# A change to a kernel

A Trainium2 kernel in Tile. Each change is traced through the code before it is run; then its result is given, and at the end why.

## The inputs

From the reference program:

~~~python
D_MODEL = 1024
BATCH = 1
SEQ = 256
DEPTH = 1
HEAD_DIM = 64
N_Q_HEADS = 8
N_KV_HEADS = 2
Q_PER_KV = N_Q_HEADS // N_KV_HEADS
ATTN_WIDTH = N_Q_HEADS * HEAD_DIM
KV_WIDTH = N_KV_HEADS * HEAD_DIM
WINDOW = 128
ATTN_BLOCK = WINDOW
ROPE_THETA = 10000.0
CONV_WIDTH = D_MODEL - ATTN_WIDTH
CONV_K = 3
IN_PROJ_WIDTH = ATTN_WIDTH + 2 * KV_WIDTH + 3 * CONV_WIDTH
SPLITS = (ATTN_WIDTH, ATTN_WIDTH + KV_WIDTH, ATTN_WIDTH + 2 * KV_WIDTH,
          ATTN_WIDTH + 2 * KV_WIDTH + CONV_WIDTH, ATTN_WIDTH + 2 * KV_WIDTH + 2 * CONV_WIDTH)
PEER_HEADS = 8
PEER_KEYS = 128
PEER_EXPERTS = PEER_KEYS * PEER_KEYS
PEER_TOPK = 16
PEER_QDIM = 256
PEER_HALF = PEER_QDIM // 2
PEER_CHUNK = 128
N_MOD = 6
EPS = 1e-6
NEG = -1e30
N_META = 16
S5_WIDTH = D_MODEL // 2
S5_GROUP = 16
S5_GROUPS = S5_WIDTH // S5_GROUP
S5_STATE = 64
DT_MIN = 1e-3
DT_MAX = 1e-1
M_HEADS = 4
M_DK = D_MODEL // 8
M_DV = D_MODEL // 4
M_QK_WIDTH = M_HEADS * M_DK
M_V_WIDTH = M_HEADS * M_DV
M_CHUNK = 64
def setup_inputs(seed=0):
    out = dict(first_inputs(seed))
    for name, value in second_inputs(seed + 1).items():
        if name != "x":
            out[name + "_2"] = value
    return out
def setup_inputs(seed=0):
    import zlib
    import numpy as np
    out = dict(_drawn_inputs(seed))
    spreads = {}
    factors = {'norm1_g': 6.857,
     'q_norm_g': 8.0,
     'k_norm_g': 8.0,
     'sinks': 64.0,
     'attn_out_g': 8.0,
     'conv_out_g': 8.0,
     'norm2_g': 8.0,
     'peer_wq': 3.906,
     'peer_subkeys': 3.933,
     'peer_u': 4.337,
     'peer_v': 3.873,
     'qk_conv_b_2': 8.0,
     's5_lambda_re_2': 64.0,
     's5_lambda_im_2': 58.248,
     's5_log_dt_2': 60.952,
     's5_b_re_2': 64.0,
     's5_b_im_2': 64.0,
     's5_c_re_2': 64.0,
     's5_c_im_2': 64.0,
     'm_norm_g_2': 7.803,
     'ln1_b_2': 2.681,
     'b_up_2': 4.607,
     'ln2_b_2': 2.759}
    for name, (base, spread) in spreads.items():
        noise = np.random.default_rng([zlib.crc32(name.encode()), seed]).standard_normal(out[name].shape)
        drawn = base * np.exp(spread * noise) if base else spread * noise
        out[name] = __import__('jax').numpy.asarray(drawn.astype(out[name].dtype))
    for name, factor in factors.items():
        out[name] = (out[name] * factor).astype(out[name].dtype)
    return out
~~~

## The kernel

This version passes the check below. Parts that the changes do not touch are left out, as marked.

~~~python
from collections import deque
from contextlib import ExitStack
import concourse.bass as bass
import concourse.tile as tile
from concourse import mybir
F32 = mybir.dt.float32
F32R = mybir.dt.float32r
F16 = mybir.dt.float16
I32 = mybir.dt.int32
U32 = mybir.dt.uint32
AF = mybir.ActivationFunctionType
ALU = mybir.AluOpType
AX = mybir.AxisListType
PSUM = bass.MemoryType.PSUM
# ... lines 15 to 25 left out
HEAD_ORDER = [0, 4, 1, 5, 2, 6, 3, 7]
VEC = {}
_n = 0
for _name, _w in (
    ("ada_b", 48), ("norm1_g", 8), ("norm2_g", 8), ("attn_g", 4), ("conv_g", 4),
    ("conv_w", 12), ("ln0_g", 8), ("ln0_b", 8), ("b_u", 4), ("b_q", 4), ("b_k", 4), ("b_v", 8),
# ... lines 32 to 37 left out
NVEC = _n
ROW = {}
_n = 0
for _name, _w in (("qkg", 640), ("sinks", 8), ("mask0", 128), ("mask1", 256)):
    ROW[_name] = (_n, _w)
# ... lines 43 to 49 stand in the diff
DRAIN_AT = 4
LEAD = 2
EARLY = (127,)
QKV_LOADS = ((), (2,), (), (2, 4), (2,), (4,), (2,), ())
# ... lines 54 to 60 stand in the diff
TP = 4
LEAD_DVE = ((), (1, 3))
# ... lines 63 to 72 stand in the diff
NC = sum(n * w for _, n, w in CAND)
class K:
    def __init__(self, ctx, tc, a, out, tap=None):
        self.tc, self.nc, self.a, self.out = tc, tc.nc, a, out
        self.tap = tap or (lambda name, ap: None)
        p = lambda name, bufs=1, **kw: ctx.enter_context(tc.tile_pool(name=name, bufs=bufs, **kw))
# ... lines 79 to 96 left out
    def over(self, side, name, **kw):
        self.stacks[side].close()
        return self.stacks[side].enter_context(self.tc.tile_pool(name=name, bufs=1, side=side, **kw))
# ... lines 100 to 104 left out
    def bank(self, name="bk"):
        return self.ps.tile([128, 512], F32, tag="b", name=name, bufs=4)
# ... lines 107 to 110 left out
    def sums(self, name):
        return [[self.single(name) for _ in range(2)] for _ in range(2)]
    def pair(self, name, n):
        x = self.rr.tile([128, 16 * K1], F32R, tag="rr", name=name)
        w = n if n % 32 == 0 else K1
        x = x[:, 0:16 * w].rearrange("p (z k t) -> p z k t", z=2, k=8)
        return x[:, 0, :, 0:n], x[:, 1, :, 0:n]
# ... lines 118 to 123 left out
    def named(self, name, n, half=0):
        if name not in self.areas:
            self.areas[name] = self.area(n, half)
        return self.areas[name]
# ... lines 128 to 137 left out
    def vec(self, name, i=0, n=1):
        o, _ = VEC[name]
        return self.vecs[:, o + i:o + i + n]
    def row(self, name, i=0, n=None):
# ... lines 142 to 145 left out
    def load(self, src, name="raw", n=1024, ring=None):
        if ring:
            t = ring[0]
            ring.rotate(-1)
        else:
            t = self.load_tile(name)
        self.issue(t[:, 0:n], src)
        return t
# ... lines 154 to 170 left out
        self.last_lo = x
        return hi, lo
    def stream(self, src, n=1024, ring=None, o=0):
        return self.split_tile(self.load(src, n=n, ring=ring), n, o)
    def split_into(self, hi, lo, x, act=False):
        if act:
            self.nc.scalar.activation(out=hi, in_=x, func=AF.Copy)
        else:
            self.nc.vector.tensor_copy(out=hi, in_=x)
        return self.nc.vector.tensor_tensor(out=lo, in0=x, in1=hi.bitcast(F32), op=ALU.subtract)
    def mm3(self, out, w, x, first, last, before=None):
        mm = self.nc.tensor.matmul
        i = mm(out, lhsT=w[0], rhs=x[0], start=first, stop=False)
        if before is not None:
            self.after(i, before)
        mm(out, lhsT=w[0], rhs=x[1], start=False, stop=False)
        return mm(out, lhsT=w[1], rhs=x[0], start=False, stop=last)
    def after(self, x, y):
        self.tc.add_manual_dep(x.ins, y.ins.name, mybir.DependencyInfo(
            mybir.DependencyClass.NoSync, mybir.DependencyReason.DATA), reason="order")
# ... lines 191 to 203 left out
    def rms_scale(self, ssq, n, width, eps):
        v = self.work(20, "rs_v", 3)[:, 0:n]
        self.nc.vector.tensor_scalar(
            out=v, in0=ssq, scalar1=1.0 / width, scalar2=eps, op0=ALU.mult, op1=ALU.add
        )
        return self.rsqrt(v)
# ... lines 210 to 218 left out
    def transposed(self, xn, k):
        if k % 2 == 0:
            self.tp = self.bank("tp")
        b = self.tp[:, (k % 2) * 256:(k % 2) * 256 + 256]
        for t in range(2):
            self.nc.tensor.transpose(
                b[:, t * 128:t * 128 + 128], xn[:, t, k * 128:k * 128 + 128], self.ident
            )
        return b
    def lead_in(self, xn, scale, bias, hi, lo, f, tiles, m=0):
        nc = self.nc
        w = [x.rearrange("p (k f) -> p k f", k=8) for x in tiles]
        banks = [self.single("lead") for _ in w]
        for t in range(2):
            o = m + 128 * t
            c = slice(o if t else 0, o + 128)
            for k in range(8):
                if k % TP == 0:
                    tp = self.bank("tp")
                    for i in range(TP):
                        nc.tensor.transpose(
                            tp[:, i * 128:i * 128 + 128], xn[:, t, (k + i) * 128:(k + i) * 128 + 128], self.ident
                        )
                b = tp[:, (k % TP) * 128:(k % TP) * 128 + 128]
                y, z, u = f[:, k, o:o + 128], scale[:, k:k + 1], bias[:, k:k + 1]
                if k % 4 in LEAD_DVE[t]:
                    nc.vector.tensor_scalar(out=y, in0=b, scalar1=z, scalar2=u, op0=ALU.mult, op1=ALU.add)
                else:
                    x = nc.scalar.activation(out=y, in_=b, func=AF.Identity, scale=z, bias=u)
# ... lines 248 to 251 left out
        c = slice(m, m + 256)
        for k in range(8):
            x = self.split_into(hi[:, k, c], lo[:, k, c], f[:, k, c])
# ... lines 255 to 257 left out
    def setup(self):
# ... lines 259 to 264 left out
        self.x1 = self.area(2048, 1).rearrange("p (t d) -> p t d", t=2)
# ... lines 266 to 270 left out
        nc.sync.dma_start(out=self.x1, in_=a["x"].rearrange("(t p) d -> p t d", p=128))
# ... lines 272 to 275 left out
    def silu_row(self, row):
        nc = self.nc
        nc.sync.dma_start(out=row, in_=self.a["c"].to_broadcast([128, 1024]))
        nc.scalar.activation(out=row, in_=row, func=AF.Silu)
        self.c_row = row
    def silu_row_at_once(self, row):
        nc, b = self.nc, self.wide("c_row")
        nc.sync.dma_start(out=row[0:1], in_=self.a["c"])
        for h in range(2):
            nc.tensor.matmul(
                b[:, h, :], lhsT=self.ones[0:1, :], rhs=row[0:1, 512 * h:512 * h + 512], start=True, stop=True
# ... lines 287 to 305 stand in the diff
        nc.vector.tensor_tensor(
            out=cols, in0=self.ada[:, 8 * m:8 * m + 8], in1=self.vec("ada_b", 8 * m, 8), op=ALU.add
        )
        for h in range(2):
            b = self.bank("ada_g")
# ... lines 311 to 317 left out
            nc.scalar.activation(out=g[:, h * 512:h * 512 + 512], in_=b, func=AF.Copy)
    def modulation(self, m, norm, name, k=0, n=8):
        nc, s = self.nc, slice(k, k + n)
# ... lines 321 to 326 left out
        sc, sh = self.mod
        i = 8 * m + k
        nc.vector.tensor_tensor(out=sh[:, s], in0=self.ada[:, i:i + n], in1=self.vec("ada_b", i, n), op=ALU.add)
        if n == 1:
            nc.vector.scalar_tensor_tensor(
                out=sc[:, s], in0=self.ada[:, i + 8:i + 9], scalar=self.mod1[:, s], in1=self.vec(norm, k),
                op0=ALU.add, op1=ALU.mult,
            )
        else:
            nc.vector.tensor_tensor(out=sc[:, s], in0=self.ada[:, i + 8:i + 8 + n], in1=self.mod1[:, s], op=ALU.add)
            nc.vector.tensor_tensor(out=sc[:, s], in0=sc[:, s], in1=self.vec(norm, k, n), op=ALU.mult)
        return sc, sh
    def rms_square(self, x, t, i, ssq, dve=False):
        junk = self.named("junk", 1024)[:, i * 256:i * 256 + 256]
        x, s = x[:, t, i * 256:i * 256 + 256], ssq[:, 4 * t + i:4 * t + i + 1]
        if dve:
            self.nc.vector.scalar_tensor_tensor(
                out=junk, in0=x, scalar=1.0, in1=x, op0=ALU.mult, op1=ALU.mult, accum_out=s
            )
        else:
            self.nc.scalar.activation(out=junk, in_=x, func=AF.Square, accum_out=s)
    def rms_rows(self, x, t, ssq, xn):
        nc = self.nc
        s = self.work(20, "rs_s", 3)[:, 0:1]
        nc.vector.tensor_reduce(out=s, in_=ssq[:, 4 * t:4 * t + 4], axis=AX.X, op=ALU.add)
        r = self.rms_scale(s, 1, 1024.0, 1e-6)
        s = 512 * t
        if t:
            self.hold(nc.vector.tensor_scalar(
# ... lines 356 to 362 stand in the diff
            for i in range(5):
# ... lines 364 to 373 stand in the diff
                    s = slice(i * 256 - 256, i * 256)
                    (nc.vector if t else ADD0(nc)).tensor_tensor(
                        out=self.x1[:, t, s], in0=us.pop(i - 1), in1=self.x1[:, t, s], op=ALU.add
                    )
                    quarter(t, i - 1)
            row(t)
# ... lines 380 to 401 left out
    def sin_cos(self, ang, tmp, sin, cos):
# ... lines 403 to 405 left out
        nc.scalar.activation(out=cos, in_=tmp, func=AF.Sin, scale=-1.0, bias=self.half_pi)
    def first_block(self):
        nc, a = self.nc, self.a
        self.rows = self.area(NROW, 1)
# ... lines 410 to 416 stand in the diff
        xn = self.named("xn", 2048).rearrange("p (t d) -> p t d", t=2)
        for t in range(2):
            for i in range(4):
                self.rms_square(self.x1, t, i, ssq[0])
            self.rms_rows(self.x1, t, ssq[0], xn)
        ws = {}
        for k in range(8):
            for per in QKV_LOADS[k]:
                i = ws.setdefault(per, [])
                i.append(self.qkv_load(len(i), per))
            for m in range(2):
                self.ada_col(m, k, self.ring)
            sc, sh = self.modulation(0, "norm1_g", "mod1", k, 1)
            nc.scalar.activation(
# ... lines 431 to 437 stand in the diff
                self.qkv_tile(kw, ws[4][k // 4], k // 4, 4)
        self.tap("h1hi", self.h1)
        self.issue(self.rows, a["rows"])
        self.in_order = False
# ... lines 442 to 448 stand in the diff
        wo = [[w[:, 0, :], w[:, 1, :]] for w in (self.wide("wo"), self.wide("wo"))]
        def term(i, k0):
            self.aux_steps()
            self.pops(POPS[12 + i + 4 - k0])
            return [z[:, k0 + i, :] for z in self.mg], self.stream(a["sA"][18 + k0 + i], ring=self.wring)
        self.sum_rows(wo, 4, lambda i: term(i, 4), held=0)
        part = self.named("qk_qr", 2560, 1)[:, 0:2048].rearrange("p (t d) -> p t d", t=2)
        for t in range(2):
            for h in range(2):
                nc.scalar.activation(
                    out=part[:, t, h * 512:h * 512 + 512], in_=wo[t][h], func=AF.Copy, scale=self.rc[:, t:t + 1]
                )
# ... lines 461 to 476 stand in the diff
        self.tap("x1", self.x1)
        self.h2 = self.pair("h2", 256)
        self.in_order = True
        self.lead = self.lead_in(
            xn, sc2, shift2, *self.h2, self.h1, [self.load(a["sA"][26 + i], ring=self.wring) for i in range(LEAD)]
        )
        self.tap("h2hi", self.h2[0].bitcast(F32))
    def qkv_load(self, i, per):
        n = i if per == 2 else 4 + i
        w = self.load_tile() if n < 3 else self.st.tile([128, W], F32R, tag="hi", name="raw_hi", bufs=3)[:, 0:1024].bitcast(F32)
        self.issue(w, self.a["sA"][n])
        return w.rearrange("p (k f) -> p k f", k=per)
    def qkv_tile(self, out, w, i, per):
        for kk in range(per):
            k = per * i + kk
            for t in range(2):
                self.last = self.nc.tensor.matmul(
                    out[:, t, 0:1024 // per], lhsT=self.h1[:, k, t * 128:t * 128 + 128], rhs=w[:, kk, :],
                    start=k == 0, stop=k == 7,
                )
    def aux_steps(self):
        for _ in range(self.aux_n.pop(0) if self.aux_n else len(self.aux)):
            if self.aux:
                self.ada_col(*self.aux.pop(0))
    def conv_branch(self):
        nc = self.nc
        hp = self.area(4 * 258).rearrange("p (c t) -> p c t", c=4)
        y = self.area(1024).rearrange("p (c t) -> p c t", c=4)
        nc.vector.memset(hp[:, :, 0:2], 0.0)
# ... lines 506 to 524 stand in the diff
        self.ssq_b = self.wide("cvq")[:, :, 0]
        for c in range(4):
            b = feat(6 + 3 * c)
            cc = self.f256("cc")
            nc.scalar.activation(out=cc, in_=b, func=AF.Copy)
# ... lines 530 to 533 left out
            nc.scalar.activation(out=cb, in_=b, func=AF.Copy)
            nc.vector.tensor_scalar(
                out=y[:, c, :], in0=hp[:, c, 0:256], scalar1=self.vec("conv_w", c), scalar2=None, op0=ALU.mult
            )
            for j in (1, 2):
                nc.vector.scalar_tensor_tensor(
                    out=y[:, c, :], in0=hp[:, c, j:j + 256], scalar=self.vec("conv_w", 4 * j + c),
# ... lines 541 to 545 left out
        self.mg = self.pair("mg", 256)
        for c in range(4):
            h = self.f256("h_f")
            nc.scalar.activation(out=h, in_=y[:, c, :], func=AF.Copy, scale=self.vec("conv_g", c))
            self.split_into(self.mg[0][:, 4 + c, :], self.mg[1][:, 4 + c, :], h)
        self.rc = self.rms_scale(self.ssq_b, 2, 512.0, 1e-6)
# ... lines 552 to 560 left out
    def attention_parts(self):
        two = lambda n, x: x.rearrange("p (t n) -> p t n", t=2)
        both = self.named("qk_qr", 2560, 1)
        A = self.att = {n: two(n, x) for n, x in (
            ("qk", both[:, 0:1280]), ("qr", both[:, 1280:2560]), ("tmp", self.area(1280, 1)))}
        A["v"] = two("v", self.area(256, 1))
        A["qT"] = self.area(1024, 1).rearrange("p (c n) -> p c n", c=4)
        A["kT"] = self.area(256, 1)
        A["ao"] = two("ao", self.area(1024, 1))
        A["s"] = [self.named(n, 0).rearrange("p (h k) -> p h k", h=8) for n in ("junk", "xn")]
# ... lines 571 to 573 left out
        for n, w in (("ssq", 20), ("den", 16), ("nm", 16), ("es", 16), ("ssq2", 2), ("m", 16)):
            A[n] = self.sm(w, "at_" + n)
        q = lambda fn, *args: self.later(0, fn, *args)
        for t in range(2):
            q(self.at_squares, t)
        q(self.at_rms)
        for t in range(2):
            q(self.at_scale, t)
            q(self.at_rope, t)
        for t in range(2):
            q(self.at_transpose, t)
        for h0 in (0, 4):
            q(self.at_scores, 0, h0)
        q(self.at_max, 0)
        q(self.at_exp, 0)
        for h0 in (0, 2, 4, 6):
            q(self.at_scores, 1, h0)
        q(self.at_max, 1)
        q(self.at_exp, 1)
        q(self.at_weights, 0, 0)
        q(self.at_values, 0)
        q(self.at_weights, 1, 0)
        q(self.at_weights, 1, 1)
# ... lines 597 to 600 left out
    def pops(self, n):
        for _ in range(min(n, len(self.queue))):
            _, fn, args = self.queue.popleft()
            fn(*args)
    def at_squares(self, t):
        nc, A = self.nc, self.att
# ... lines 607 to 609 left out
        nc.vector.tensor_reduce(
            out=A["ssq"][:, t * 10:t * 10 + 10], in_=tmp[:, t, :].rearrange("p (h d) -> p h d", d=64),
            axis=AX.X, op=ALU.add,
        )
    def at_rms(self):
        self.att["r"] = self.rms_scale(self.att["ssq"], 20, 64.0, 1e-6)
    def at_scale(self, t):
        nc, A = self.nc, self.att
        qk, tt = A["qk"], self.nc.vector.tensor_tensor
        rt = A["r"][:, t * 10:t * 10 + 10].unsqueeze(2)
        for x, o, h, h0 in ((self.qb[t], 0, 8, 0), (self.kvb[t][:, 0:128], 512, 2, 8)):
            tt(
                out=qk[:, t, o:o + 64 * h].rearrange("p (h d) -> p h d", d=64),
                in0=x.rearrange("p (h d) -> p h d", d=64), in1=rt[:, h0:h0 + h].to_broadcast([128, h, 64]),
                op=ALU.mult,
            )
        nc.scalar.activation(out=A["v"][:, t, :], in_=self.kvb[t][:, 128:256], func=AF.Copy)
        tt(out=qk[:, t, :], in0=qk[:, t, :], in1=self.row("qkg"), op=ALU.mult)
    def at_rope(self, t):
        A, tt = self.att, self.nc.vector.tensor_tensor
        x, y, z = (A[n][:, t, :].rearrange("p (h s d) -> p h s d", s=2, d=32) for n in ("qk", "qr", "tmp"))
        cos = self.cos[:, t, :].unsqueeze(1).to_broadcast([128, 10, 32])
        sin = self.sin[:, t, :].unsqueeze(1).to_broadcast([128, 10, 32])
        tt(out=y[:, :, 0, :], in0=x[:, :, 0, :], in1=cos, op=ALU.mult)
        tt(out=z[:, :, 0, :], in0=x[:, :, 1, :], in1=sin, op=ALU.mult)
        tt(out=y[:, :, 0, :], in0=y[:, :, 0, :], in1=z[:, :, 0, :], op=ALU.subtract)
        tt(out=y[:, :, 1, :], in0=x[:, :, 1, :], in1=cos, op=ALU.mult)
        tt(out=z[:, :, 1, :], in0=x[:, :, 0, :], in1=sin, op=ALU.mult)
        tt(out=y[:, :, 1, :], in0=y[:, :, 1, :], in1=z[:, :, 1, :], op=ALU.add)
    def at_transpose(self, t):
        nc, A = self.nc, self.att
        b = self.bank("qT")
        for c in range(4):
            nc.tensor.transpose(b[:, c * 128:c * 128 + 128], A["qr"][:, t, c * 128:c * 128 + 128], self.ident)
        nc.scalar.activation(
            out=A["qT"][:, :, t * 128:t * 128 + 128], in_=b.rearrange("p (c n) -> p c n", c=4), func=AF.Copy
        )
        b = self.bank("kT")
        nc.tensor.transpose(b[:, 0:128], A["qr"][:, t, 512:640], self.ident)
        nc.scalar.activation(out=A["kT"][:, t * 128:t * 128 + 128], in_=b[:, 0:128], func=AF.Copy)
    def at_scores(self, n, h0):
        nc, A = self.nc, self.att
        kw = 128 * (n + 1)
        per = 512 // kw
# ... lines 654 to 662 stand in the diff
            out=A["s"][n][:, h0:h0 + per, :], in0=b.rearrange("p (h k) -> p h k", h=per), scalar=0.125,
            in1=mask.unsqueeze(1).to_broadcast([128, per, kw]), op0=ALU.mult, op1=ALU.add,
        )
    def at_max(self, n):
        nc, A = self.nc, self.att
        c8 = slice(8 * n, 8 * n + 8)
        m8 = A["m"][:, c8]
        nc.vector.tensor_reduce(out=m8, in_=A["s"][n], axis=AX.X, op=ALU.max)
        nc.vector.tensor_tensor(out=m8, in0=m8, in1=self.row("sinks"), op=ALU.max)
        nc.vector.tensor_scalar(out=A["nm"][:, c8], in0=m8, scalar1=-1.0, scalar2=None, op0=ALU.mult)
        nc.vector.tensor_tensor(out=A["es"][:, c8], in0=self.row("sinks"), in1=m8, op=ALU.subtract)
    def at_exp(self, n):
        nc, A = self.nc, self.att
        c8 = slice(8 * n, 8 * n + 8)
        den, es, s = A["den"], A["es"], A["s"][n]
        nc.scalar.activation(out=es[:, c8], in_=es[:, c8], func=AF.Exp)
        for h in range(8):
            i = 8 * n + h
            nc.scalar.activation(
                out=s[:, h, :], in_=s[:, h, :], func=AF.Exp, bias=A["nm"][:, i:i + 1], accum_out=den[:, i:i + 1]
# ... lines 683 to 685 left out
    def at_weights(self, n, j):
        nc, A = self.nc, self.att
        for h0 in (0, 4):
            b = self.bank("eT")
            for h in range(4):
                nc.tensor.transpose(
                    b[:, h * 128:h * 128 + 128], A["s"][n][:, h0 + h, j * 128:j * 128 + 128], self.ident
                )
            nc.scalar.activation(
                out=A["eT"][n][:, j, h0:h0 + 4, :], in_=b.rearrange("p (h q) -> p h q", h=4), func=AF.Copy
            )
    def at_values(self, n):
# ... lines 698 to 704 stand in the diff
                    start=j == 0, stop=j == n,
                )
        ao = A["ao"][:, n, :]
        nc.vector.tensor_tensor(
            out=ao.rearrange("p (h d) -> p h d", d=64), in0=ob.rearrange("p (h d) -> p h d", d=64),
            in1=A["den"][:, 8 * n:8 * n + 8].unsqueeze(2).to_broadcast([128, 8, 64]), op=ALU.mult,
        )
        nc.scalar.activation(
            out=A["tmp"][:, n, 0:512], in_=ao, func=AF.Square, accum_out=A["ssq2"][:, n:n + 1]
        )
# ... lines 715 to 724 stand in the diff
        for n in range(2):
            nc.tensor.transpose(b[:, n * 128:n * 128 + 128], ao[:, n, c * 128:c * 128 + 128], self.ident)
        h = self.f256("h_f")
        nc.scalar.activation(out=h, in_=b[:, 0:256], func=AF.Copy, scale=self.vec("attn_g", c))
        self.split_into(self.mg[0][:, c, :], self.mg[1][:, c, :], h)
    def later(self, cost, fn, *args):
        self.queue.append((cost, fn, args))
# ... lines 732 to 737 left out
    def drain(self):
        while self.queue:
            _, fn, args = self.queue.popleft()
            fn(*args)
    def routing(self):
        nc, a = self.nc, self.a
        hi, lo = self.h2
# ... lines 745 to 748 left out
        sc = ar(4096).rearrange("p (t n k) -> p t n k", t=2, n=16)
        rt = self.rt = {"sc": sc}
# ... lines 751 to 761 left out
        for n0 in range(0, 16, 4):
            qs = []
            for n in range(n0, n0 + 4):
                if n < LEAD:
                    b = self.lead[n]
                else:
                    w = [x.rearrange("p (k f) -> p k f", k=8) for x in self.stream(a["sA"][26 + n])]
                    b = self.bank("pq")
                    for k in range(8):
                        self.mm3(b[:, 0:256], [x[:, k, :] for x in w], [hi[:, k, :], lo[:, k, :]], k == 0, k == 7)
                q = self.f256("peer_q")
                nc.scalar.activation(out=q, in_=b[:, 0:256], func=AF.Copy)
                qs.append(q)
                self.pump(1.3)
            for t in range(2):
                b = self.bank("psc")
# ... lines 778 to 782 left out
                nc.scalar.activation(
                    out=sc[:, t, n0:n0 + 4, :], in_=b.rearrange("p (n k) -> p n k", n=4), func=AF.Copy
                )
            for t in range(2):
                for n in range(n0, n0 + 4):
                    self.later(1.0, self.top16, sc[:, t, n, :], rt["vals"][:, t, n, :], rt["idu"][:, t, n, :], 128)
        self.in_order = False
        self.tap("sc", sc)
        for t in range(2):
            self.later(1.0, self.candidates, t)
# ... lines 793 to 927 left out
    def expert_out(self, j):
        nc = self.nc
        v = self.stream(self.a["v"][j])
# ... lines 931 to 933 left out
        nc.scalar.activation(out=whi, in_=w, func=AF.Copy)
        nc.vector.tensor_tensor(out=wlo, in0=w, in1=whi.bitcast(F32), op=ALU.subtract)
        return (whi, wlo), v
    def rows_of(self, acc, t, x, v, first, last, before=None, halves=(0, 1)):
        x = [z[:, t * 128:t * 128 + 128] for z in x]
        for h in halves:
            done = self.mm3(
                acc[t][h], x, [z[:, h * 512:h * 512 + 512] for z in v], first, last, before
            )
        self.last = done
        return done
    def sum_rows(self, acc, n, term, after=None, held=HELD):
        for i in range(n - held):
            x, v = term(i)
            for t in range(2):
                self.rows_of(acc, t, x, v, i == 0, i == n - 1)
            if after:
                after(i)
        last = [term(i) for i in range(n - held, n)]
        if held:
            x = self.nc.scalar.activation(out=self.work(1, "root"), in_=self.ones[:, 0:1], func=AF.Sqrt)
            self.after(x, self.last_hi)
        done = None
        for t, h in HALVES if held else ():
            for i, (x, v) in enumerate(last):
                before = done if i == 0 else None
                done = self.rows_of(acc, t, x, v, n == held and i == 0, i == held - 1, before, (h,))
    def experts(self):
# ... lines 962 to 971 left out
        acc = self.sums("pe")
        def after(j):
            if j == 63:
                self.open_lo()
            self.pump(0.9)
        self.sum_rows(acc, 128, lambda j: early.pop(j) if j in early else self.expert_out(j), after)
        self.drain()
        st = [self.work(12, "ln_st", 3) for _ in range(2)]
        self.add_gated(
            acc, self.gate2, lambda t, i: self.ln_stats(self.x1[:, t, :], i // 2, st[t]) if i % 2 else None,
            lambda t: self.norm_row(t, st[t]),
        )
    def open_lo(self):
# ... lines 985 to 989 left out
        self.x1 = self.ca([128, 2, 1024], "x1")
        nc.sync.dma_start(out=self.x1, in_=self.x1_dram)
        self.hT = self.pair("hT", L)
        self.later(6.0, self.meta_norm)
        self.later(1.0, lambda: self.silu_row(self.ca([128, 1024], "row")))
        self.gate2 = self.ca([128, 4 * L], "gate2", tag="u")[:, 0:1024]
# ... lines 996 to 1002 stand in the diff
        nc = self.nc
        self.x1_dram = nc.dram_tensor("x1", (128, 2, 1024), F32).ap()
        nc.sync.dma_start(out=self.x1_dram, in_=self.x1)
        self.open_lo()
        self.drain()
    def second_block(self):
# ... lines 1009 to 1014 left out
        h0 = self.x1
# ... lines 1016 to 1020 left out
        lead = self.lead_in(h0, self.vec("ln0_g", 0, 8), self.vec("ln0_b", 0, 8), *self.hT, f, ws, M)
# ... lines 1022 to 1025 left out
        for c in range(4):
            b = lead[c] if c < LEAD else self.project(c, L)
# ... lines 1028 to 1031 left out
        for p in range(16):
            self.later(2.8, self.s5_pair, p, u)
            if p:
                self.later(0, self.s5_read, p - 1, u)
            for step in steps[2 * p:2 * p + 2]:
                self.later(*step)
        self.later(0, self.s5_read, 15, u)
# ... lines 1039 to 1041 left out
        for c in range(8):
            last, vt = vt, self.values(c + 1) if c < 7 else None
            self.value_rows(c, last, v)
# ... lines 1045 to 1054 left out
        rows = cb([128, 2, 4, 256], "m_rows", tag="raw_qk")
        rest = list(self.queue)
        self.queue.clear()
        heads = self.mlstm_heads(qkc, v, rows)
        while heads or rest:
            for item in (heads.pop(0) if heads else []):
                self.later(*item)
            self.queue.extend(rest[:4])
            rest = rest[4:]
        for n, name in enumerate(("b_o", "b_gs", "b_gm")):
# ... lines 1065 to 1097 left out
        acc = self.sums("w_o")
        self.sum_rows(acc, 8, lambda k: ([mix[:, z, k, :] for z in range(2)], self.stream(a["wo"][k])))
        self.add_residual(acc, h0, self.norm_row)
        h1 = self.x1
# ... lines 1102 to 1107 left out
        acc = self.sums("ff")
# ... lines 1109 to 1136 left out
        def last(t, st):
# ... lines 1138 to 1272 left out
        ts, tt, act = nc.vector.tensor_scalar, nc.vector.tensor_tensor, nc.scalar.activation
# ... lines 1274 to 1440 left out
        ts, tt = nc.vector.tensor_scalar, nc.vector.tensor_tensor
# ... lines 1442 to 1446 left out
        tt(out=rad, in0=re, in1=dt, op=ALU.mult)
        nc.scalar.activation(out=rad, in_=rad, func=AF.Exp)
        tt(out=th, in0=im, in1=dt, op=ALU.mult)
        self.reduce_angle(th, k)
        self.sin_cos(th, k, si, co)
        tt(out=cr, in0=rad, in1=co, op=ALU.mult)
        ts(out=cr, in0=cr, scalar1=-1.0, scalar2=None, op0=ALU.add)
        tt(out=ci, in0=rad, in1=si, op=ALU.mult)
        tt(out=q, in0=re, in1=re, op=ALU.mult)
        tt(out=k, in0=im, in1=im, op=ALU.mult)
        tt(out=q, in0=q, in1=k, op=ALU.add)
        nc.vector.reciprocal(out=q, in_=q)
        tt(out=si, in0=cr, in1=re, op=ALU.mult)
        tt(out=k, in0=ci, in1=im, op=ALU.mult)
        tt(out=si, in0=si, in1=k, op=ALU.add)
        tt(out=co, in0=ci, in1=re, op=ALU.mult)
        tt(out=k, in0=cr, in1=im, op=ALU.mult)
        tt(out=co, in0=co, in1=k, op=ALU.subtract)
        tt(out=cr, in0=si, in1=q, op=ALU.mult)
        tt(out=ci, in0=co, in1=q, op=ALU.mult)
# ... lines 1467 to 1470 left out
        tt(out=x[0], in0=c_re, in1=cib, op=ALU.mult)
        tt(out=x[1], in0=c_im, in1=crb, op=ALU.mult)
        tt(out=x[0], in0=x[0], in1=x[1], op=ALU.add)
        tt(out=x[2], in0=c_im, in1=cib, op=ALU.mult)
        tt(out=c_re, in0=c_re, in1=crb, op=ALU.mult)
        tt(out=c_re, in0=c_re, in1=x[2], op=ALU.subtract)
# ... lines 1477 to 1479 left out
    def s5_turns(self, p):
# ... lines 1481 to 1492 left out
        nc.scalar.activation(out=cn, in_=fr, func=AF.Sin, scale=-TWO_PI, bias=self.half_pi)
    def s5_pair(self, p, u):
        nc = self.nc
        tt = nc.vector.tensor_tensor
        r0 = 32 * (p % 4)
        cn, sn = (x[:, p, :] for x in self.turn)
        bu = [self.single("bu")[:, 0:L] for _ in range(2)]
# ... lines 1500 to 1506 left out
        tt(out=wr, in0=bu[0], in1=cn, op=ALU.mult)
        tt(out=t1, in0=bu[1], in1=sn, op=ALU.mult)
        tt(out=wr, in0=wr, in1=t1, op=ALU.add)
        tt(out=wi, in0=bu[1], in1=cn, op=ALU.mult)
        tt(out=t1, in0=bu[0], in1=sn, op=ALU.mult)
        tt(out=wi, in0=wi, in1=t1, op=ALU.subtract)
        dec = self.s5c["rad"][:, p:p + 1].to_broadcast([128, L])
# ... lines 1514 to 1525 left out
    def s5_read(self, p, u):
# ... lines 1527 to 1529 left out
        if p % 4 == 0:
            self.yb = self.bank("s5y")[:, 0:256]
        yb = self.yb
        for z, x in enumerate((wr, wi)):
# ... lines 1534 to 1537 left out
        if p % 4 == 3:
# ... lines 1539 to 1543 left out
            self.split_into(self.yg[0][:, c, :], self.yg[1][:, c, :], y)
def lay_out(x):
    import numpy as np
    f32 = np.float32
    one = lambda n: np.asarray(x[n])[0]
    def stationary(w):
        k, f = w.shape
        return w.reshape(k // 128, 128, f // 128, 128).transpose(2, 1, 0, 3).reshape(f // 128, 128, k)
    def moving(w, n):
        k, f = w.shape
        return w.reshape(k // (128 * n), n, 128, f).transpose(0, 2, 1, 3).reshape(-1, 128, n * f)
    def cols(v):
        v = np.asarray(v).reshape(-1)
        return v.reshape(-1, 128).T
    out = {}
    w_in = one("w_in")
    qp = np.concatenate([np.arange(64) + 64 * h for h in HEAD_ORDER])
    conv = stationary(w_in[:, 768:]).reshape(3, 4, 128, 1024)
# ... lines 1562 to 1568 stand in the diff
    out["pos"] = np.asarray(x["positions"])[0].reshape(2, 128).T
    out["ada"] = one("ada_w").reshape(1024, 48, 128).transpose(1, 2, 0)
    out["c"] = np.asarray(x["c"])
    out["subkeys"] = one("peer_subkeys").reshape(16, 128, 128).transpose(2, 0, 1)
    out["u"] = one("peer_u").reshape(128, 128, 8, 128).transpose(1, 3, 2, 0).reshape(128, 128, 1024)
    out["v"] = one("peer_v").reshape(128, 128, 1024).transpose(1, 0, 2)
    ident = np.eye(128, dtype=f32)
    iota = np.broadcast_to(np.arange(128, dtype=f32), (128, 128))
    invf = f32(10000.0) ** (-np.arange(0, 64, 2, dtype=f32) / f32(64))
    qi, kj = np.arange(128)[:, None], np.arange(256)[None, :]
    near = (qi + 128 - kj >= 0) & (qi + 128 - kj < 128)
    mask = np.where(near, f32(0), f32(-1e30))
# ... lines 1581 to 1587 stand in the diff
    b_if[0:4], b_if[32:36] = b_in[3584:3588], b_in[3588:3592]
# ... lines 1589 to 1595 stand in the diff
        "lam_re": s5("s5_lambda_re"), "lam_im": s5("s5_lambda_im"),
        "log_dt": np.repeat(s5("s5_log_dt"), 64), "s5_d": two("s5_d"), "mnorm_g": two("m_norm_g"),
        "ln1_g": two("ln1_g"), "ln1_b": two("ln1_b"), "b_up": two("b_up"),
    }
    out["vecs"] = np.concatenate([cols(given[n]) for n in VEC], 1)
    assert out["vecs"].shape[1] == NVEC
    lay_out_2(out, two, stationary)
    return {n: np.ascontiguousarray(v) for n, v in out.items()}
def lay_out_2(out, two, stationary):
# ... lines 1605 to 1607 left out
    out["sC"] = stationary(np.concatenate([w[:, 0:3584], w[:, 3592:5640]], 1))
    wif = np.zeros((128, 8, 36), f32)
    for z in range(2):
        wif[:, :, 32 * z:32 * z + 4] = w[:, 3584 + 4 * z:3588 + 4 * z].reshape(8, 128, 4).transpose(1, 0, 2)
    out["wif"] = wif.reshape(128, 288)
    glu = stationary(np.asarray(two("s5_w_glu"))[0])
    out["glu"] = glu.reshape(2, 8, 128, 512).transpose(1, 2, 0, 3).reshape(8, 128, 1024)
    out["mwo"] = stationary(np.asarray(two("m_w_out"))[0])
    out["wo"] = np.asarray(two("w_o"))[0].reshape(8, 128, 1024)
    out["up"] = stationary(np.asarray(two("w_up"))[0])
    out["down"] = np.asarray(two("w_down"))[0].reshape(32, 128, 1024)
# ... lines 1619 to 1624 left out
    out["sel"] = sel.reshape(4, 512)
    s5b = np.zeros((4, 2, 16, 2, 4, 2, 64), f32)
    s5c = np.zeros((2, 64, 2, 16, 2, 16), f32)
    for z, (bn, cn) in enumerate((("s5_b_re", "s5_c_re"), ("s5_b_im", "s5_c_im"))):
        bm = np.asarray(two(bn))[0].reshape(4, 4, 2, 64, 16)
        cm = np.asarray(two(cn))[0].reshape(16, 2, 16, 64)
# ... lines 1631 to 1633 left out
    out["s5b"] = s5b.reshape(128, 2, 4, 128)
    out["s5c"] = s5c.reshape(128, 2, 16, 32)
# ... lines 1636 to 1654 left out
def kernel(**inputs):
# ... lines 1656 to 1658 left out
    return r.results[0]["out_0"].reshape(1, T, D)
~~~

## The check

Each version is built for the chip and then run in the instruction-level simulator with its race detector on. The run must end, and the outputs must be finite and agree with the reference within bounds. A version can fail by a data race, a semaphore race, a deadlock, NaN or inf, wrong values, a read of memory that it has not written, or a refusal by the build. The simulator fills memory that was never written with NaN and refuses most reads of bytes that still belong to an earlier tile. Tile gives a tile its slot at its first write; tiles of one tag take their slots in the order in which the code first writes them, while other ready work may be reordered; a deadlock over slots is found when the kernel is built.

## Change 1, to the kernel above

~~~diff
--- before.py
+++ after.py
@@ -43,7 +43,6 @@
     _n += _w
 NROW = _n
 CAND = [(0, 1, 16), (1, 7, 8), (8, 8, 1)]
-POOLED = 3
 HELD = 3
 LATER = (3,)
 LATER_HI = (2, 6)
@@ -54,7 +53,6 @@
 NATIVE2 = (2,)
 AHEAD = 3
 TAP_ACT, ROWS_POOL, NORM_ACT, YIN_ACT = True, ((0, 0), (0, 1)), (1, 3), True
-PART_POOL = (1,)
 SQ_DVE = (1,)
 HALVES = ((0, 0), (0, 1), (1, 0), (1, 1))
 P_U, P_V, P_QK, P_S = 0.9, 2.5, 0.6, 2.4
@@ -63,10 +61,9 @@
 FREE = 2
 META = 0.5
 ADD0 = lambda nc: nc.vector
-NATIVE = (0, 1, 2, 3, 4, 5)
-POPS = (7, 0, 0, 0, 2, 3, 3, 3, 1, 1, 0, 1, 2, 2, 2, 2, 0, 0, 0, 0)
+POPS = (7, 0, 0, 2, 4, 4, 2, 0, 1, 1, 2, 1, 2, 1, 1, 1, 0, 0, 0, 0)
 RING, WRING, ARING = 6, 3, 3
-AUX = (0, 0, 0, 0, 1, 1, 1, 1, 2, 2, 2, 2, 4, 4, 4)
+AUX = (0, 0, 0, 1, 1, 1, 2, 2, 2, 2, 2, 2, 3, 3, 3)
 A_PUMP, B_PUMP = 1.8, 2.5
 K1, K1_BUFS = 288, 12
 W = 1024 + 32
@@ -287,19 +284,15 @@
             )
         nc.scalar.activation(out=row, in_=b.rearrange("p h n -> p (h n)"), func=AF.Silu)
         self.c_row = row
-    def ada_col(self, m, f, ring=None, pool=False, paced=False):
+    def ada_col(self, m, f, ring=None, paced=False):
         nc = self.nc
         x, i = self.load(self.a["ada"][8 * m + f], ring=ring), 8 * m + f
         col = self.ada[:, i:i + 1]
-        if pool:
-            nc.gpsimd.tensor_tensor(out=x, in0=x, in1=self.c_row, op=ALU.mult)
-            nc.scalar.activation(out=x, in_=x, func=AF.Copy, accum_out=col)
-        else:
-            x = nc.vector.scalar_tensor_tensor(
-                out=x, in0=x, scalar=1.0, in1=self.c_row, op0=ALU.mult, op1=ALU.mult, accum_out=col
-            )
-            if paced:
-                self.after(x, self.last_lo)
+        x = nc.vector.scalar_tensor_tensor(
+            out=x, in0=x, scalar=1.0, in1=self.c_row, op0=ALU.mult, op1=ALU.mult, accum_out=col
+        )
+        if paced:
+            self.after(x, self.last_lo)
     def ada_gate(self, m, g):
         nc = self.nc
         cols = self.sm(8, f"gate{m}")
@@ -356,7 +349,7 @@
                 out=xn[:, t, 0:s], in0=x[:, t, 0:s], scalar1=r, scalar2=None, op0=ALU.mult
             ))
         nc.scalar.activation(out=xn[:, t, s:1024], in_=x[:, t, s:1024], func=AF.Copy, scale=r)
-    def add_gated(self, acc, gate, quarter, row):
+    def add_gated(self, acc, gate, quarter, row, scale=None):
         nc = self.nc
         for t in range(2):
             us = {}
@@ -364,10 +357,13 @@
                 s = slice(i * 256, i * 256 + 256)
                 if i < 4:
                     us[i] = self.f256("gated")
-                    x = nc.vector.tensor_tensor(
-                        out=us[i], in0=acc[t][i // 2][:, (i % 2) * 256:(i % 2) * 256 + 256], in1=gate[:, s],
-                        op=ALU.mult,
-                    )
+                    y = acc[t][i // 2][:, (i % 2) * 256:(i % 2) * 256 + 256]
+                    if scale is None:
+                        x = nc.vector.tensor_tensor(out=us[i], in0=y, in1=gate[:, s], op=ALU.mult)
+                    else:
+                        x = nc.vector.scalar_tensor_tensor(
+                            out=us[i], in0=y, scalar=scale[:, t:t + 1], in1=gate[:, s], op0=ALU.mult, op1=ALU.mult
+                        )
                     if t and i == 0:
                         self.after(x, self.last_r)
                 if i:
@@ -410,7 +406,6 @@
         gate1 = self.area(1024)
         self.ring = deque(self.area(1024, 1) for _ in range(RING))
         self.ring += [self.area(1024) for _ in range(WRING)]
-        self.h1s = self.pair("h1", 256)
         self.h1 = self.named("eT1", 2048).rearrange("p (k t) -> p k t", k=8)
         qw, kw = self.wide("qw"), self.wide("kvw")
         ssq = [self.sm(8, f"ssq{i}") for i in range(2)]
@@ -431,7 +426,6 @@
                 out=self.h1[:, k, :], in_=self.transposed(xn, k), func=AF.Identity, scale=sc[:, k:k + 1],
                 bias=sh[:, k:k + 1],
             )
-            self.split_into(*(x[:, k, :] for x in self.h1s), self.h1[:, k, :])
             if k % 2:
                 self.qkv_tile(qw, ws[2][k // 2], k // 2, 2)
             if k % 4 == 3:
@@ -442,7 +436,7 @@
         self.rope_tables()
         self.qb, self.kvb = ([x[:, t, :] for t in range(2)] for x in (qw, kw))
         self.attention_parts()
-        self.aux = [(m, k, self.ring, k % 8 < POOLED) for m in (2, 3, 4) for k in range(8)]
+        self.aux = [(m, k, self.ring) for m in (2, 3, 4) for k in range(8)]
         self.aux_n = list(AUX)
         self.wring = deque(self.ring.popleft() for _ in range(len(self.ring) - ARING))
         self.conv_branch()
@@ -461,16 +455,16 @@
         self.drain()
         self.ada_gate(2, gate1)
         for t in range(2):
-            e = nc.gpsimd if t in PART_POOL else nc.vector
-            e.tensor_tensor(out=part[:, t, :], in0=part[:, t, :], in1=gate1, op=ALU.mult)
-            e.tensor_tensor(out=self.x1[:, t, :], in0=self.x1[:, t, :], in1=part[:, t, :], op=ALU.add)
+            tt = nc.vector.tensor_tensor
+            tt(out=part[:, t, :], in0=part[:, t, :], in1=gate1, op=ALU.mult)
+            tt(out=self.x1[:, t, :], in0=self.x1[:, t, :], in1=part[:, t, :], op=ALU.add)
         sc2, shift2 = self.modulation(3, "norm2_g", "mod2")
         self.banks("sums1")
         wo = self.sums("wo2")
         self.sum_rows(wo, 4, lambda i: term(i, 0))
         self.add_gated(
             wo, gate1, lambda t, i: self.rms_square(self.x1, t, i, ssq[1], t in SQ_DVE),
-            lambda t: self.rms_rows(self.x1, t, ssq[1], xn),
+            lambda t: self.rms_rows(self.x1, t, ssq[1], xn), self.ra,
         )
         self.x1_dram = nc.dram_tensor("x1", (128, 2, 1024), F32).ap()
         nc.sync.dma_start(out=self.x1_dram, in_=self.x1)
@@ -506,19 +500,11 @@
         def feat(i):
             self.pops(POPS[i - 6])
             b = self.bank("pf")[:, 0:256]
-            if i - 6 in NATIVE:
-                w = self.load(self.a["sA"][i], ring=self.wring).rearrange("p (k f) -> p k f", k=8)
-                for k in range(8):
-                    x = nc.tensor.matmul(b, lhsT=w[:, k, :], rhs=self.h1[:, k, :], start=k == 0, stop=k == 7)
-                    if k == 0:
-                        self.after(x, self.last)
-            else:
-                w = [x.rearrange("p (k f) -> p k f", k=8) for x in self.stream(self.a["sA"][i], ring=self.wring)]
-                for k in range(8):
-                    x = self.mm3(
-                        b, [x[:, k, :] for x in w], [x[:, k, :] for x in self.h1s], k == 0, k == 7,
-                        None if k else self.last,
-                    )
+            w = self.load(self.a["sA"][i], ring=self.wring).rearrange("p (k f) -> p k f", k=8)
+            for k in range(8):
+                x = nc.tensor.matmul(b, lhsT=w[:, k, :], rhs=self.h1[:, k, :], start=k == 0, stop=k == 7)
+                if k == 0:
+                    self.after(x, self.last)
             self.last = x
             self.aux_steps()
             return b
@@ -654,9 +640,9 @@
         mask = self.row(f"mask{n}")
         b = self.bank("sc")
         for h in range(h0, h0 + per):
-            p0 = 64 * (h // 4)
+            p0 = 64 * (h % 2)
             nc.tensor.matmul(
-                b[:, (h - h0) * kw:(h - h0 + 1) * kw], lhsT=A["qT"][p0:p0 + 64, h % 4, n * 128:n * 128 + 128],
+                b[:, (h - h0) * kw:(h - h0 + 1) * kw], lhsT=A["qT"][p0:p0 + 64, h // 2, n * 128:n * 128 + 128],
                 rhs=A["kT"][p0:p0 + 64, 0:kw], start=True, stop=True,
             )
         nc.vector.scalar_tensor_tensor(
@@ -698,7 +684,7 @@
         nc, A = self.nc, self.att
         ob = self.bank("ob")
         for h in range(8):
-            g = h // 4
+            g = h % 2
             for j in range(n + 1):
                 nc.tensor.matmul(
                     ob[:, h * 64:h * 64 + 64], lhsT=A["eT"][n][:, j, h, :], rhs=A["v"][:, j, g * 64:g * 64 + 64],
@@ -715,10 +701,7 @@
     def at_norm(self):
         nc, A = self.nc, self.att
         self.tap("attn", A["ao"])
-        ra = self.rms_scale(A["ssq2"], 2, 512.0, 1e-6)
-        for n in range(2):
-            ao = A["ao"][:, n, :]
-            nc.vector.tensor_scalar(out=ao, in0=ao, scalar1=ra[:, n:n + 1], scalar2=None, op0=ALU.mult)
+        self.ra = self.rms_scale(A["ssq2"], 2, 512.0, 1e-6)
     def at_out(self, c):
         nc, ao = self.nc, self.att["ao"]
         b = self.bank("aoT")
@@ -996,7 +979,7 @@
         free = self.ca([128, 2, 8, L], "free", tag="big", bufs=2).rearrange("p z c t -> p (z c t)")
         ring = deque(free[:, 1024 * i:1024 * i + 1024] for i in range(FREE))
         for k in range(8):
-            self.later(1.2, self.ada_col, 5, k, ring, False, True)
+            self.later(1.2, self.ada_col, 5, k, ring, True)
         self.later(2.0, self.ada_gate, 5, self.gate2)
         self.s5_prepare(free)
     def only_second(self):
@@ -1562,7 +1545,7 @@
     sA = [
         moving(w_in[:, qp], 2), moving(w_in[:, 512:768], 4),
         conv[[1, 2, 0]].transpose(1, 0, 2, 3).reshape(12, 128, 1024),
-        one("w_out").reshape(8, 128, 1024), stationary(one("peer_wq")),
+        one("w_out")[np.concatenate([qp, np.arange(512, 1024)])].reshape(8, 128, 1024), stationary(one("peer_wq")),
     ]
     out["sA"] = np.concatenate(sA)
     out["x"] = np.asarray(x["x"])[0]
@@ -1581,7 +1564,7 @@
     full = lambda v: np.broadcast_to(np.asarray(v, f32).reshape(1, -1), (128, np.size(v)))
     qkg = np.concatenate([np.tile(one("q_norm_g"), 8), np.tile(one("k_norm_g"), 2)])
     out["mats"] = np.concatenate([ident, iota, full(invf)], 1)
-    out["rows"] = np.concatenate([full(qkg), full(one("sinks")), mask[:, 128:], mask], 1)
+    out["rows"] = np.concatenate([full(qkg), full(one("sinks").reshape(-1)[HEAD_ORDER]), mask[:, 128:], mask], 1)
     two = lambda n: x[n + "_2"]
     b_in = np.asarray(two("b_in"))[0]
     b_if = np.zeros(128, f32)
@@ -1589,7 +1572,7 @@
     s5 = lambda n: np.asarray(two(n))[0]
     given = {
         "ada_b": x["ada_b"], "norm1_g": x["norm1_g"], "norm2_g": x["norm2_g"],
-        "attn_g": x["attn_out_g"], "conv_g": x["conv_out_g"], "conv_w": x["conv_w"],
+        "attn_g": one("attn_out_g").reshape(-1)[qp], "conv_g": x["conv_out_g"], "conv_w": x["conv_w"],
         "ln0_g": two("ln0_g"), "ln0_b": two("ln0_b"), "b_u": b_in[0:512], "b_q": b_in[512:1024],
         "b_k": b_in[1024:1536], "b_v": b_in[1536:2560], "b_o": b_in[2560:3584], "b_if": b_if,
         "b_gs": b_in[3592:4616], "b_gm": b_in[4616:5640], "cw2": two("qk_conv_w"), "cb2": two("qk_conv_b"),
~~~

### Trace

1. The diff, hunk by hunk.
   - `POOLED`, `PART_POOL` and `NATIVE` go. `POPS` and `AUX` get new counts.
   - `ada_col` loses its `pool` branch; the gpsimd multiply goes.
   - `add_gated` gains `scale`: a `scalar_tensor_tensor` from PSUM with a [128,1] scalar.
   - `self.h1s`, an `rr` pair, goes with its per-k split.
   - `aux` tuples lose a field.
   - The x1 update is on VectorE for both t. The second `add_gated` call gets `self.ra`.
   - `feat` always multiplies raw weights by `self.h1`.
   - `at_scores`: `p0 = 64 * (h % 2)`, chunk `h // 2`, bank `sc`. `at_values`: `g = h % 2`.
   - `at_norm` only stores `self.ra`.
   - The `ada_col` call for gate 5 drops an argument.
   - `lay_out` permutes the rows of `w_out`, `sinks` and `attn_out_g`.

2. Do the `ada_col` calls still match? The signature is `(m, f, ring=None, paced=False)`. The aux tuple `(m, k, self.ring)` fills three. `self.later(1.2, self.ada_col, 5, k, ring, True)` puts True in `paced`. `first_block` passes `m, k, self.ring`. AUX sums to 3 + 12 + 9 = 24, equal to the 3*8 items. Closed.

3. Is the head permutation consistent? Q columns follow `qp`, so position h holds head HEAD_ORDER[h]: 0,4,1,5,2,6,3,7. Chunk `h // 2` holds positions 2c and 2c+1, at partitions 0 and 64. Position 0 is head 0 with kv 0 at p0 = 0. Position 3 is head 5, at p0 = 64 in chunk 1, with kv 1. Position 7 is head 7, kv 1. `g = h % 2` picks the same kv head in V. `sinks` is indexed by HEAD_ORDER, `attn_g` and the first 512 `w_out` rows by `qp`. `q_norm_g` repeats per head. The arithmetic agrees.

4. Does moving the RMS factor keep the value? `ra[:, n]` is per token, with tile n on the partitions. The later four-row sum contains only `mg[0..3]`, the attention half, and its output rows are those tokens. Thus `scale[:, t:t + 1]` multiplies the right rows, and `rc` still scales the other half in `part`. `self.drain()` precedes the call, so `at_norm` has written `ra`. The new operation has one PSUM tensor, one SBUF tensor and a pointer scalar, so the single-PSUM-tensor rule holds. `rs_v` has three slots; the result tile inside `rsqrt` is left out. On the printed lines only row 0's scale is made before the last read of `ra`. No failure follows there.

5. The x1 update on VectorE uses SBUF operands at the same start partition, in the old order. Closed.

6. What do the score matmuls share? `b = self.bank("sc")` is one 512-column fp32 tile, 2048 bytes, so one bank. Before, n = 0 and h0 = 0 gave h = 0..3, all with p0 = 0; h0 = 4 gave p0 = 64 throughout, in its own tile. For n = 1, per = 2, and each pair (0,1), (2,3), (4,5), (6,7) also kept one p0. Every `sc` tile was therefore fed by one row tile.

7. The new trips. For n = 0, h0 = 0:
   - h = 0: rows 0..63, columns 0..127.
   - h = 1: rows 64..127, columns 128..255.
   - h = 2: rows 0..63, columns 256..383.
   - h = 3: rows 64..127, columns 384..511.

   All four write partitions 0..127 of the same bank. For n = 1, h0 = 6: h = 6 uses rows 0..63 into columns 0..255, and h = 7 rows 64..127 into 256..511. The first trip, the last and every one between mix the two row tiles.

8. Does anything keep those apart? The matmuls are on one engine, with no wait and no `after` between them. Disjoint columns do not help: the Trainium skill's PSUM page says different row tiles cannot access one bank at the same time, that software must synchronise them, and that two such writes of one tiling mode to one bank and quadrant raise a collision from 4 fp32 columns up. Here they are 128 or 256 wide. In-order completion does not separate them either, since the skill's TensorE page has matmuls of different row groups running concurrently, about 4 ns apart. Tile gives a TensorE pair queue order only. Nothing printed closes this.

9. Do the feature matmuls still read h1? `self.h1` is the area `named("eT1", 2048)`. POPS now accumulates over the twelve features as 7,7,7,9,13,17,19,19,20,21,23,24. The queue's items 22 and 23 are `at_weights` (1,0) and (1,1), whose output has 2*8*128 = 2048 columns. They are issued before the feature at index 10. Formerly the total was 21 at index 11, and indices 6 to 11 read `h1s`. If `A["eT"][1]` is the `eT1` area, indices 10 and 11 would read exponentials in place of h1. The defining lines (571 to 573) are left out, so this stays a serious but unproven second fault, appearing only in values.

10. Are the scores written before use under the new pops? Items 1..9 come through index 3, and transposes 8 and 9 precede scores 10 and 11 in the queue. `popleft` keeps that order. Closed.

11. Weighing. The permutation, the moved scale and the signatures hold. The mixed row tiles in one `sc` bank occur on every `at_scores` call, rest on printed lines, and come before the possible `eT1` overwrite. The forecast is a PSUM bank conflict between score matmuls that nothing orders; wrong values are the next candidate should that conflict not be reported.

Verdict before the run: it fails with a data race (chance of passing: 17 in 100).

### Result

The version failed with a data race.

~~~text
PsumBankConflict: PSUM bank conflict (core 0): PE WRITE(sc_407) and the earlier PE WRITE(sc_407) both use PSUM bank 3, partitions 0-31, and nothing orders them: the earlier instruction is PE instruction #93 and engine PE is only synchronized with PE instructions through #79. PSUM collision: two Tensor Engine matmuls from different row tiles (stationary operands at SBUF partitions 0 and 64, tiling mode 64x128) write the same PSUM bank quadrant (partitions 0-127 and 0-127) without ordering. The PE array runs different row tiles of one tiling mode concurrently; on trn2 this is NRT error 1004 (PSUM_COLLISION) at 4 or more fp32 columns per matmul and silently wrong sums at 1-2 columns.
Prior Instruction I-408 :  PE Matmult out=[dt.float32@sc_407_set:[[512, 128], [1, 128]]] in=[dt.float32@s_hi_84_set+14344:[[16384, 64], [1, 128]], dt.float32@s_hi_84_set+13320:[[16384, 64], [1, 128]]] start_tensor_calc=True stop_tensor_calc=True tile_size=(64, 128) tile_position=(0, 0) 
Current Instruction I-409 :  PE Matmult out=[dt.float32@sc_407_set+128:[[512, 128], [1, 128]]] in=[dt.float32@s_hi_84_set+1062920:[[16384, 64], [1, 128]], dt.float32@s_hi_84_set+1061896:[[16384, 64], [1, 128]]] start_tensor_calc=True stop_tensor_calc=True tile_size=(64, 128) tile_position=(64, 0) 
~~~

## Trying a fix

Steps 6 to 8 found it: I-408 and I-409 are heads 0 and 1 in sc_407, row tiles 0 and 64, set off by `p0 = 64 * (h % 2)`. Each `sc` bank needs heads of one parity. Step 9's eT1 overwrite is likely; its pops must follow the features.

~~~diff
--- before.py
+++ after.py
@@ -62,5 +62,5 @@
 META = 0.5
 ADD0 = lambda nc: nc.vector
-POPS = (7, 0, 0, 2, 4, 4, 2, 0, 1, 1, 2, 1, 2, 1, 1, 1, 0, 0, 0, 0)
+POPS = (7, 0, 0, 2, 4, 4, 2, 0, 1, 1, 0, 0, 2, 2, 2, 2, 0, 0, 0, 0)
 RING, WRING, ARING = 6, 3, 3
 AUX = (0, 0, 0, 1, 1, 1, 2, 2, 2, 2, 2, 2, 3, 3, 3)
@@ -640,12 +640,14 @@
         mask = self.row(f"mask{n}")
         b = self.bank("sc")
-        for h in range(h0, h0 + per):
-            p0 = 64 * (h % 2)
+        g, c0 = h0 // 4, h0 % 4
+        p0 = 64 * g
+        s = A["s"][n].rearrange("p (c g) k -> p c g k", g=2)
+        for c in range(c0, c0 + per):
             nc.tensor.matmul(
-                b[:, (h - h0) * kw:(h - h0 + 1) * kw], lhsT=A["qT"][p0:p0 + 64, h // 2, n * 128:n * 128 + 128],
+                b[:, (c - c0) * kw:(c - c0 + 1) * kw], lhsT=A["qT"][p0:p0 + 64, c, n * 128:n * 128 + 128],
                 rhs=A["kT"][p0:p0 + 64, 0:kw], start=True, stop=True,
             )
         nc.vector.scalar_tensor_tensor(
-            out=A["s"][n][:, h0:h0 + per, :], in0=b.rearrange("p (h k) -> p h k", h=per), scalar=0.125,
+            out=s[:, c0:c0 + per, g, :], in0=b.rearrange("p (h k) -> p h k", h=per), scalar=0.125,
             in1=mask.unsqueeze(1).to_broadcast([128, per, kw]), op0=ALU.mult, op1=ALU.add,
         )
~~~

Calls with `h0` below 4 fill positions 0, 2, 4 and 6 from partition 0; the others fill the odd positions from partition 64. Each bank then has one row tile, and the strided view returns scores to position order. The pops reach 21 at the last feature and 29 after index 15, as in the passing version. The remaining risks are the split view and values or slots hidden until now; a pass is likely. Chance of passing: 84 in 100.

The patched version passed the check.

The run confirms that one row tile per `sc` bank clears the conflict, and that values and slots pass; it was not run on a chip. The score hunks cure the fault with the same number of matmuls and banks, without added waits. The `POPS` hunk guesses at left-out lines, was not tested alone and gives up part of the change's schedule. "heads 0 and 1" are positions; position 1 holds head 4.

## Why change 1 failed

The deciding rule, from the Trainium skill's PSUM page, is that different row tiles of one tiling mode may not write one bank and quadrant unordered; the conflict goes by bank and quadrant, so disjoint columns do not help. Before the change, `p0 = 64 * (h // 4)` gave every four-head or two-head group one row tile. With 128 or 256 fp32 columns per matmul, the page measures error 1004, so a chip is expected to raise that error; not run here.

The trace in hindsight. Steps 6 to 8 decided it.

Step 1 has one slip: it says the second `add_gated` call gets `self.ra`, but of the two printed calls it is the first, the one in `first_block`. Nothing rests on it. The counts hold on recounting: AUX sums to 24, POPS accumulates to 24 over the twelve features, and the `at_weights` items for n = 1 are 22 and 23.

Step 9's second fault rests on left-out lines that define `A["eT"][1]`, and the first run stopped before it could show. The patched version holds the pops at 21 through the last feature, so items 22 and 23 come after the reads of `h1`. Its pass therefore leaves open whether the old pops would have given wrong values. Step 4 leans on the unseen `rsqrt` tile; the patched version kept the moved factor and passed on values.

To carry over. When a change alters which partitions feed matmuls that share a PSUM tile, list the row tile of every matmul written into each bank; two different row tiles of one tiling mode in one bank and quadrant need ordering or separate tiles, even with disjoint columns.
